# A change to a kernel

A Trainium2 kernel in raw Bass. Each change is traced through the code before it is run; then its result is given, and at the end why.

## The inputs

From the reference program:

~~~python
D_MODEL = 1024
BATCH = 1
SEQ = 256
DEPTH = 1
MIX_WIDTH = D_MODEL
HEAD_DIM = 64
ATTN_WIDTH = MIX_WIDTH // 2
N_ATTN_HEADS = ATTN_WIDTH // HEAD_DIM
CONV_WIDTH = MIX_WIDTH - ATTN_WIDTH
CONV_GROUPS = 8
CONV_KERNEL = 31
MOBA_BLOCK = 256
MOBA_TOPK = 3
Q_CHUNK = 32
N_BUCKETS = 32
MAX_DISTANCE = 1024
FFN_HIDDEN = 2816
FFN_CONV = 3
EPS = 1e-6
NEG = -1e30
kernel_name = "hymba_moba_conformer_convffn_adaln"
_drawn_inputs = setup_inputs
def setup_inputs(seed: int = 0) -> dict:
    key = jax.random.key(seed)
    ks = jax.random.split(key, 20)
    D, F = D_MODEL, FFN_HIDDEN
    n_in = 3 * ATTN_WIDTH + 2 * CONV_WIDTH
    nrm = jax.random.normal
    f32 = jnp.float32
    return {
        "x": nrm(ks[0], (BATCH, SEQ, D), f32),
        "c": nrm(ks[1], (BATCH, D), f32),
        "rel_bias": 0.5 * nrm(ks[2], (N_ATTN_HEADS, N_BUCKETS), f32),
        "ada_w": 0.5 * D ** -0.5 * nrm(ks[3], (DEPTH, D, 6 * D), f32),
        "ada_b": 0.02 * nrm(ks[4], (DEPTH, 6 * D), f32),
        "norm1_g": 1.0 + 0.05 * nrm(ks[5], (DEPTH, D), f32),
        "w_in": D ** -0.5 * nrm(ks[6], (DEPTH, D, n_in), f32),
        "q_norm_g": 1.0 + 0.05 * nrm(ks[7], (DEPTH, HEAD_DIM), f32),
        "k_norm_g": 1.0 + 0.05 * nrm(ks[8], (DEPTH, HEAD_DIM), f32),
        "conv_dw_w": CONV_KERNEL ** -0.5 * nrm(ks[9], (DEPTH, CONV_KERNEL, CONV_WIDTH), f32),
        "conv_dw_b": 0.02 * nrm(ks[10], (DEPTH, CONV_WIDTH), f32),
        "conv_norm_g": 1.0 + 0.05 * nrm(ks[11], (DEPTH, CONV_WIDTH), f32),
        "conv_norm_b": 0.02 * nrm(ks[12], (DEPTH, CONV_WIDTH), f32),
        "w_out": MIX_WIDTH ** -0.5 * nrm(ks[13], (DEPTH, MIX_WIDTH, D), f32),
        "norm2_g": 1.0 + 0.05 * nrm(ks[14], (DEPTH, D), f32),
        "w_up": D ** -0.5 * nrm(ks[15], (DEPTH, D, 2 * F), f32),
        "ffn_dw_w": FFN_CONV ** -0.5 * nrm(ks[16], (DEPTH, FFN_CONV, 2 * F), f32),
        "ffn_dw_b": 0.02 * nrm(ks[17], (DEPTH, 2 * F), f32),
        "w_down": F ** -0.5 * nrm(ks[18], (DEPTH, F, D), f32),
    }
def setup_inputs(seed=0):
    import zlib
    import numpy as np
    out = dict(_drawn_inputs(seed))
    spreads = {}
    factors = {'rel_bias': 2.933,
     'ada_b': 2.775,
     'norm1_g': 6.585,
     'q_norm_g': 8.0,
     'k_norm_g': 8.0,
     'conv_dw_b': 8.0,
     'conv_norm_g': 7.189,
     'conv_norm_b': 29.733,
     'norm2_g': 3.757,
     'ffn_dw_b': 8.0}
    for name, (base, spread) in spreads.items():
        noise = np.random.default_rng([zlib.crc32(name.encode()), seed]).standard_normal(out[name].shape)
        drawn = base * np.exp(spread * noise) if base else spread * noise
        out[name] = __import__('jax').numpy.asarray(drawn.astype(out[name].dtype))
    for name, factor in factors.items():
        out[name] = (out[name] * factor).astype(out[name].dtype)
    return out
~~~

## The kernel

This version passes the check below. Parts that the changes do not touch are left out, as marked.

~~~python
import math
from contextlib import ExitStack
import numpy as np
import concourse.bass as bass
from concourse import mybir
D_MODEL, SEQ = 1024, 256
HEADS, HEAD_DIM = 8, 64
CONV_TAPS, FFN_TAPS = 31, 3
FFN_HIDDEN = 2816
N_BUCKETS, MAX_DISTANCE = 32, 1024
EPS, NEG = 1e-6, -1e30
P = 128
KT = D_MODEL // P
ST = SEQ // P
CT = D_MODEL // 2 // P
FT = FFN_HIDDEN // P
SLOT = 2048
ADA_GROUPS = [(0, 1, 2, 3), (4, 5, 10, 11), (6, 7, 8, 9)]
UP_DOWN = [("up", 0), ("up", 1)]
for _i in range(FT // 2):
# ... lines 21 to 27 stand in the diff
    STREAM.append(_s)
    for _ in range(ADA_AFTER.get(_s, 0)):
        STREAM.append(("ada", _ada))
# ... lines 31 to 37 stand in the diff
RAW, PARTS = 6, 3
COLS = {}
_at = 0
for _name, _n in [("c", KT), ("norm1_g", KT), ("norm2_g", KT), ("sh1_b", KT), ("sc1_b", KT), ("sh2_b", KT),
                  ("sc2_b", KT), ("conv_w", CT * CONV_TAPS), ("conv_b", CT), ("gn_g", CT), ("gn_b", CT),
                  ("ffn_w", 2 * FT * FFN_TAPS), ("ffn_b", 2 * FT), ("q_g", 1), ("k_g", 1)]:
    COLS[_name] = (_at, _n)
    _at += _n
# ... lines 46 to 49 left out
TAPS += [(t, i - LEAD * (t == 3)) for i in range(LEAD, CONV_TAPS) for t in (1, 3)]
TAPS += [(3, i) for i in range(CONV_TAPS - LEAD, CONV_TAPS)]
PAIR_TAPS = (TAPS.index((1, CONV_TAPS - 1)) + 1, len(TAPS))
MULTS = [(t, i) for t in (0, 2) for i in range(CONV_TAPS)]
MULTS_PER_STEP = 7
# ... lines 55 to 62 left out
def hymba_layer(nc, stream, x_t, x_rows, cols_in, ada_b_gates, rel_bias, out):
    f32, f32r = mybir.dt.float32, mybir.dt.float32r
    ALU, ACT = mybir.AluOpType, mybir.ActivationFunctionType
    toeplitz_rows = nc.dram_tensor("toeplitz_rows", [HEADS, 384], f32, kind="Internal").ap()
    ctx = ExitStack()
    with ctx:
# ... lines 69 to 72 left out
        bank = [ctx.enter_context(nc.psum_tensor(f"bank{i}", [P, 512], f32)) for i in range(8)]
# ... lines 74 to 77 left out
        xmod = sb("xmod", [P, KT, SEQ])
        act_hi = sb("act_hi", [P, KT, SEQ], f32r)
        act_lo = sb("act_lo", [P, KT, SEQ], f32r)
        xr = sb("xr", [P, ST, D_MODEL])
# ... lines 82 to 85 left out
        mod_rows = sb("mod_rows", [P, 512])
        scale = sb("scale", [P, 2, KT])
# ... lines 88 to 90 left out
        ident = sb("ident", [P, P])
        ones = sb("ones", [P, P])
# ... lines 93 to 95 left out
        table = sb("table", [HEADS, N_BUCKETS])
        bias_rows = sb("bias_rows", [HEADS, 384])
        bias = sb("bias", [P, HEADS, SEQ])
        glu_gate = sb("glu_gate", [P, 2, SEQ])
        glu = sb("glu", [P, CT, SEQ + CONV_TAPS - 1])
        conv = sb("conv", [P, CT, SEQ])
        gn_stat = sb("gn_stat", [P, ST * 8])
        gn_inv = sb("gn_inv", [P, ST * 8])
        gn_rstd = sb("gn_rstd", [8, SEQ])
        qk = sb("qk", [P, CT, 2 * SEQ])
        qk_sq = gate[:, 0, :].rearrange("p (a b) -> p a b", a=2)
        qk_stat = sb("qk_stat", [P, ST * 16])
        qk_inv = sb("qk_inv", [P, ST * 16])
        qk_rstd = sb("qk_rstd", [16, SEQ])
        q_gain = sb("q_gain", [P, 1])
        v = gate[:, 1, :].rearrange("p (t n) -> p t n", t=ST)
        prob = sb("prob", [P, 3, 384])
        prob_t = sb("prob_t", [P, 2, 384])
        peak = sb("peak", [P, 2 * HEADS])
        npeak = sb("npeak", [P, 2 * HEADS])
        total = sb("total", [P, 2 * HEADS])
        rtotal = sb("rtotal", [P, 2 * HEADS])
        ssq2 = sb("ssq2", [P, 2 * ST])
        half2 = sb("half2", [P, ST])
        diag = sb("diag", [P, ST, P])
        rms2 = sb("rms2", [P, ST])
        rinv2 = sb("rinv2", [P, ST])
        tmp = qk
# ... lines 124 to 134 left out
        ada_used, w_used = sem("ada_used"), sem("w_used")
        hi_done, lo_done = sem("hi_done"), sem("lo_done")
        silu_c_ready, xsq_ready, ssq_ready, rms_ready = (sem(s) for s in ("silu_c_ready", "xsq_ready", "ssq_ready", "rms_ready"))
        mod_done, mod_rows_ready, mod_cols_ready = sem("mod_done"), sem("mod_rows_ready"), sem("mod_cols_ready")
        mod_cols_read = sem("mod_cols_read")
        gate_bc, gate_ready = sem("gate_bc"), sem("gate_ready")
        xn_full, xn_hi, xn_lo = sem("xn_full"), sem("xn_hi"), sem("xn_lo")
        sig_ready, glu_ready = sem("sig_ready"), sem("glu_ready")
        tap, tap_mult, pool_tap = sem("tap"), sem("tap_mult"), sem("pool_tap")
# ... lines 144 to 149 left out
        gn_mean, gn_centred, gn_sq, gn_ssq, gn_std, gn_inverted, gn_turned, gn_rs, gn_bc, gn_scaled, gn_silu, mix_hi, mix_lo = (
            sem(s) for s in ("gn_mean", "gn_centred", "gn_sq", "gn_ssq", "gn_std", "gn_inverted", "gn_turned", "gn_rs", "gn_bc", "gn_scaled",
# ... lines 152 to 157 left out
        out_part, out_ready, stored = sem("out_part"), sem("out_ready"), sem("stored")
# ... lines 159 to 165 left out
            return raw[:, AT[kind, i] % RAW, :]
        def arrived(eng, kind, i):
            n = AT[kind, i]
            eng.wait_ge(raw_ready[n % RAW], 16 * (n // RAW + 1))
        def parts(m):
            return w_hi[:, m % PARTS, :], w_lo[:, m % PARTS, :]
        def tap_prod(n):
            return xmod[:, n % KT, :]
# ... lines 174 to 180 stand in the diff
            sp.dma_start(cols[:, :], cols_in).then_inc(cols_ready, 16)
            for n, (kind, i) in enumerate(STREAM):
                if n >= RAW:
                    k0, i0 = STREAM[n - RAW]
                    if k0 == "ada":
                        sp.wait_ge(ada_used, i0 + 1)
                    else:
                        sp.wait_ge(lo_done, SP_AT[k0, i0] + 1)
# ... lines 189 to 191 left out
                if (kind, i) == ("v", 1):
                    sp.wait_ge(rows_stored, 16)
                    sp.dma_start(bias[:, :, :], bass.AP(toeplitz_rows.tensor, 0, [[1, P], [384, HEADS], [1, SEQ]])
                                 ).then_inc(bias_ready, 16)
                if (kind, i) == ("qk", 3):
# ... lines 197 to 199 left out
            for t in range(ST):
                for n in range(2):
                    sp.wait_ge(out_ready, 2 * t + n + 1)
                    sp.dma_start(out[t, :, n * 512:(n + 1) * 512], xmod[:, 4 * t + 2 * n:4 * t + 2 * n + 2, :].rearrange("p a b -> p (a b)")).then_inc(stored, 16)
            sp.wait_ge(stored, 16 * 2 * ST)
        @block.gpsimd
        def _(pool):
# ... lines 207 to 213 left out
            chained(nc.gpsimd.memset(ones[:, :], 1.0))
            chained(nc.gpsimd.memset(half_mean[:, :], 0.0))
            chained(nc.gpsimd.memset(glu[:, :, 0:CONV_TAPS - 1], 0.0))
            chained(nc.gpsimd.memset(from_group[:, :, :], 0.0))
            chained(nc.gpsimd.memset(to_group[:, :, :], 0.0))
            chained(nc.gpsimd.memset(ident[:, :], 0.0))
# ... lines 220 to 224 left out
            chained(nc.gpsimd.affine_select(out=ident[:, :], in_=ident[:, :], compare_op=ALU.not_equal, fill=1.0,
# ... lines 226 to 232 left out
            for b, lo, hi in bucket_ranges():
                n = hi - lo + 1
                chained(nc.gpsimd.tensor_copy(bias_rows[:, P - 1 + lo:P + hi],
                                              table[:, b:b + 1].to_broadcast([HEADS, n])))
            pool.dma_start(toeplitz_rows, bias_rows[:, :]).then_inc(rows_stored, 16)
            added = 0
            for n, (j, i) in enumerate(MULTS):
# ... lines 240 to 242 left out
                if i >= 2:
                    pool.wait_ge(pool_tap, added)
                nc.gpsimd.tensor_tensor(conv[:, j, :], conv[:, j, :], tap_prod(n), ALU.add).then_inc(pool_tap, 1)
                added += 1
        @block.scalar
        def _(act):
            def split_hi(m):
                if m >= len(SPLIT):
                    return
                arrived(act, *SPLIT[m])
                if m >= PARTS:
                    act.wait_ge(w_used, m - PARTS + 1)
                nc.scalar.activation(w_hi[:, m % PARTS, :], slot(*SPLIT[m]), ACT.Copy).then_inc(hi_done, 1)
# ... lines 256 to 258 left out
            nc.scalar.activation(xmod[:, :, :], xt[:, :, :], ACT.Square).then_inc(xsq_ready, 1)
            act.wait_ge(consts_ready, 1)
            act.wait_ge(ssq_ready, 1)
            nc.scalar.activation(rms[:, :], bank[7][:, 0:SEQ], ACT.Sqrt, scale=1.0 / D_MODEL,
                                 bias=eps[:, :]).then_inc(rms_ready, 1)
            split_hi(0)
            act.wait_ge(xhat_ready, 1)
            act.wait_ge(mod_cols_read, 2)
            for k in range(KT):
                nc.scalar.activation(act_hi[:, k, :], xt[:, k, :], ACT.Identity, scale=scale[:, 0, k:k + 1],
                                     bias=shift[:, 0, k:k + 1]).then_inc(xn_hi, 1)
            split_hi(1)
            def conv_gate(j):
                act.wait_ge(w_used, SP_AT["conv", j] + 1)
# ... lines 273 to 276 left out
            def qk_raw_out(j):
                act.wait_ge(w_used, SP_AT["qk", j] + 1)
                nc.scalar.activation(qk[:, j, :], bank[j % 2][:, :], ACT.Copy).then_inc(qk_raw, 1)
# ... lines 280 to 282 left out
            def after(m):
                kind, i = SPLIT[m]
                if kind == "conv":
                    conv_gate(i)
                elif kind == "qk":
                    qk_raw_out(i)
                    if i == CT - 1:
                        act.wait_ge(qk_ssq, CT)
                        nc.scalar.activation(qk_stat[:, :], bank[6][:, 0:ST * 16], ACT.Sqrt, scale=1.0 / HEAD_DIM,
                                             bias=eps[:, :]).then_inc(qk_std, 1)
            done_mults, sigs = [0], [0]
            def mults(count):
                for n in range(done_mults[0], min(done_mults[0] + count, len(MULTS))):
                    j, i = MULTS[n]
                    if sigs[0] <= j:
                        return
                    w = col("conv_w", j * CONV_TAPS + i)
                    if i == 0:
                        act.wait_ge(glu_ready, j + 1)
                        nc.scalar.activation(conv[:, j, :], glu[:, j, 0:SEQ], ACT.Identity, scale=w,
                                             bias=col("conv_b", j)).then_inc(tap_mult, 1)
                    else:
                        if n >= KT:
                            act.wait_ge(pool_tap, sum(k > 0 for _, k in MULTS[:n - KT + 1]))
                        nc.scalar.activation(tap_prod(n), glu[:, j, i:i + SEQ], ACT.Copy, scale=w).then_inc(tap_mult, 1)
                    done_mults[0] = n + 1
# ... lines 309 to 319 stand in the diff
                    n = 2 * h + t
                    act.wait_ge(peaked, h + 1)
                    nc.scalar.activation(prob[:, h % 3, a:b], prob[:, h % 3, a:b], ACT.Exp, bias=npeak[:, n:n + 1],
                                         accum_out=total[:, n:n + 1]).then_inc(exped, 1)
            def turn_copy(h):
                act.wait_ge(turned, h + 1)
                if h >= 2:
                    act.wait_ge(attended, h - 1)
                nc.scalar.activation(prob_t[:, h % 2, :], bank[2][:, 0:384], ACT.Copy).then_inc(turned_copied, 1)
            def att_hi_part(j):
                act.wait_ge(attended, 2 * j + 2)
                nc.scalar.activation(act_hi[:, j, :], bank[3][:, 0:SEQ], ACT.Copy).then_inc(att_hi, 1)
            def gn_square(g):
                act.wait_ge(gn_centred, g + 1)
# ... lines 334 to 340 stand in the diff
                    act.wait_ge(gn_scaled, j + 1)
                    nc.scalar.activation(xmod[:, CT + j, :], conv[:, j, :], ACT.Silu, bias=col("gn_b", j)).then_inc(gn_silu, 1)
                for j in range(CT):
                    act.wait_ge(gn_silu, j + 1)
                    nc.scalar.activation(act_hi[:, CT + j, :], xmod[:, CT + j, :], ACT.Copy).then_inc(mix_hi, 1)
# ... lines 346 to 368 stand in the diff
                    split_hi(SPLIT_AT_HEAD[h])
            att_hi_part(CT - 1)
            split_hi(SP_AT["up", 1])
            for i in range(2 * ST):
                act.wait_ge(x2_ready, i + 1)
                nc.scalar.activation(xmod[:, 2 * i:2 * i + 2, :].rearrange("p a b -> p (a b)"),
                                     xr[:, i // 2, (i % 2) * 512:(i % 2) * 512 + 512], ACT.Square,
                                     accum_out=ssq2[:, i:i + 1]).then_inc(x2_sq, 1)
                t = i // 2
                if i % 2 == 0:
                    act.wait_ge(x2_sq, i + 1)
                    nc.scalar.activation(half2[:, t:t + 1], ssq2[:, i:i + 1], ACT.Identity, scale=1.0 / D_MODEL,
                                         bias=eps[:, :]).then_inc(x2_half, 1)
                else:
                    act.wait_ge(x2_sq, i + 1)
                    act.wait_ge(x2_half, t + 1)
                    nc.scalar.activation(rms2[:, t:t + 1], ssq2[:, i:i + 1], ACT.Sqrt, scale=1.0 / D_MODEL,
                                         bias=half2[:, t:t + 1]).then_inc(x2_std, 1)
            split_hi(SP_AT["up", 2])
            for k in range(KT):
                act.wait_ge(x2_turned, k - k % 2 + 2)
                nc.scalar.activation(xt[:, k, :], bank[k // 2][:, (k % 2) * SEQ:(k % 2) * SEQ + SEQ], ACT.Identity,
                                     scale=scale[:, 1, k:k + 1], bias=shift[:, 1, k:k + 1]).then_inc(xn2_full, 1)
            def tap_two(t):
                act.wait_ge(w_used, SP_AT["up", t] + 1)
                if t >= 2:
                    act.wait_ge(hidden, t - 1)
                for g in range(2):
                    nc.scalar.activation(ug[:, t % 2, g, :], bank[4 + 2 * (t % 2) + g][:, 0:SEQ], ACT.Identity,
                                         scale=col("ffn_w", (g * FT + t) * FFN_TAPS + 2),
# ... lines 399 to 402 left out
            def hid_high(t):
                act.wait_ge(hidden, t + 1)
                if t >= 4:
                    act.wait_ge(w_used, SP_AT["down", t // 2 - 2] + 1)
                nc.scalar.activation(hid_hi[:, t % 4, :], hid[:, t % 2, :], ACT.Copy).then_inc(hid_hi_ready, 1)
# ... lines 408 to 411 left out
            m0 = SP_AT["up", 0]
            for m in range(m0, len(SPLIT)):
                if m > m0 and SPLIT[m - 1][0] == "up":
                    after_up(SPLIT[m - 1][1])
                if m > m0:
                    split_hi(m + 2)
            gate_out(2)
            gate_out(3)
        @block.vector
        def _(dve):
            def split_lo(m):
                if m >= len(SPLIT):
                    return
                dve.wait_ge(hi_done, m + 1)
                arrived(dve, *SPLIT[m])
                if m >= PARTS:
                    dve.wait_ge(w_used, m - PARTS + 1)
                nc.vector.tensor_tensor(w_lo[:, m % PARTS, :], slot(*SPLIT[m]),
                                        w_hi[:, m % PARTS, :].bitcast(f32), ALU.subtract).then_inc(lo_done, 1)
            dve.wait_ge(rms_ready, 1)
            nc.vector.reciprocal(rinv[:, :], rms[:, :]).then_inc(rinv_ready, 1)
            dve.wait_ge(rinv_ready, 1)
            dve.wait_ge(xt_ready, 16)
            for k in range(KT):
                last = nc.vector.tensor_tensor(xt[:, k, :], xt[:, k, :], rinv[:, :], ALU.mult)
            last.then_inc(xhat_ready, 1)
            nc.vector.tensor_scalar(q_gain[:, :], col("q_g"), HEAD_DIM ** -0.5, None, ALU.mult)
            def xn_low(k):
                dve.wait_ge(xn_full, k + 1)
                dve.wait_ge(xn_hi, k + 1)
                nc.vector.tensor_tensor(act_lo[:, k, :], xmod[:, k, :], act_hi[:, k, :].bitcast(f32),
# ... lines 443 to 451 stand in the diff
                                        cols_of(scale_b).rearrange("p (q j) -> p q j", q=2), ALU.add).then_inc(mod_cols_read, 1)
                dve.wait_ge(mod_cols_read, 2 * which + 1)
                nc.vector.scalar_tensor_tensor(scale[:, which, :], scale[:, which, :], 1.0, cols_of(gain), ALU.add,
                                               ALU.mult).then_inc(mod_cols_read, 1)
                dve.wait_ge(mod_cols_read, 2 * which + 2)
            split_lo(0)
            mod_columns(0, "norm1_g", "sh1_b", "sc1_b")
            dve.wait_ge(xhat_ready, 1)
            for k in range(KT):
                nc.vector.tensor_scalar(xmod[:, k, :], xt[:, k, :], scale[:, 0, k:k + 1], shift[:, 0, k:k + 1],
# ... lines 462 to 465 left out
            split_lo(1)
            done_taps, glus = [0], [0]
            def taps(n):
                for n_tap in range(done_taps[0], min(done_taps[0] + n, len(TAPS))):
# ... lines 470 to 472 left out
                    w = col("conv_w", j * CONV_TAPS + i)
                    if i == 0:
                        dve.wait_ge(glu_ready, j + 1)
                        nc.vector.tensor_scalar(conv[:, j, :], glu[:, j, 0:SEQ], w, col("conv_b", j), ALU.mult,
                                                ALU.add).then_inc(tap, 1)
                    else:
                        dve.wait_ge(tap, TAPS.index((j, i - 1)) + 1)
                        nc.vector.scalar_tensor_tensor(conv[:, j, :], glu[:, j, i:i + SEQ], w, conv[:, j, :],
                                                       ALU.mult, ALU.add).then_inc(tap, 1)
                    done_taps[0] = n_tap + 1
            def after(m):
                kind, j = SPLIT[m]
                if kind == "conv":
                    dve.wait_ge(sig_ready, j + 1)
                    nc.vector.tensor_tensor(glu[:, j, CONV_TAPS - 1:], bank[j % 2][:, SEQ:2 * SEQ],
# ... lines 488 to 490 left out
            for m in range(SP_AT["v", 0] + 1):
                if m >= 1:
                    after(m - 1)
                if m + 2 < SP_AT["v", 1]:
                    split_lo(m + 2)
                elif m == SP_AT["v", 0]:
                    split_lo(m + 1)
                if 2 <= m < SP_AT["v", 0]:
                    taps(TAPS_PER_STEP)
            dve.wait_ge(mod_done, 2)
            dve.wait_ge(gates_b_ready, 16)
            nc.vector.tensor_tensor(gates_b[:, :], bank[2][:, :], gates_b[:, :], ALU.add).then_inc(mod_rows_ready, 1)
            def gn_centre(g):
                dve.wait_ge(gn_mean, g + 1)
                dve.wait_ge(tap, PAIR_TAPS[g])
                dve.wait_ge(pool_tap, (g + 1) * (CONV_TAPS - 1))
                both = conv[:, 2 * g:2 * g + 2, :].rearrange("p a b -> p (a b)")
                nc.vector.tensor_tensor(both, both, bank[GN_BANK[g]][:, :], ALU.subtract).then_inc(gn_centred, 1)
            def gn_scale():
                dve.wait_ge(gn_sq, 2)
                for j in range(CT):
                    dve.wait_ge(gn_bc, j // 2 + 1)
                    half = slice((j % 2) * SEQ, (j % 2) * SEQ + SEQ)
                    nc.vector.scalar_tensor_tensor(conv[:, j, :], conv[:, j, :], col("gn_g", j),
                                                   bank[GN_BANK[j // 2]][:, half], ALU.mult, ALU.mult).then_inc(gn_scaled, 1)
            def mix_low():
                for j in range(CT):
                    dve.wait_ge(mix_hi, j + 1)
                    nc.vector.tensor_tensor(act_lo[:, CT + j, :], xmod[:, CT + j, :], act_hi[:, CT + j, :].bitcast(f32),
                                            ALU.subtract).then_inc(mix_lo, 1)
            def qk_normalise(j):
                dve.wait_ge(qk_bc, j + 1)
                dve.wait_ge(qk_raw, j + 1)
                for part, gain in enumerate((q_gain[:, :], col("k_g"))):
                    cut = slice(part * SEQ, (part + 1) * SEQ)
                    nc.vector.scalar_tensor_tensor(qk[:, j, cut], qk[:, j, cut], gain, bank[j % 2][:, cut], ALU.mult,
                                                   ALU.mult).then_inc(qk_normed, 1)
            dve.wait_ge(qk_std, 1)
            nc.vector.reciprocal(qk_inv[:, :], qk_stat[:, :]).then_inc(qk_inverted, 1)
            taps(4)
            dve.wait_ge(qk_turned, 1)
            nc.vector.tensor_copy(qk_rstd[:, :], bank[6][0:16, SEQ:2 * SEQ]).then_inc(qk_rs, 1)
# ... lines 533 to 546 stand in the diff
                    dve.wait_ge(turned, h - 2)
                for t, (a, b, c) in enumerate(ROWS):
                    n = 2 * h + t
                    nc.vector.tensor_tensor_reduce(prob[:, h % 3, a:b], bank[h % 2][:, a:b], bias[:, h, SEQ - 1 - c::-1],
                                                   1.0, 2 * NEG, ALU.add, ALU.max, peak[:, n:n + 1]).then_inc(biased, 1)
                dve.wait_ge(biased, 2 * h + 2)
                nc.vector.tensor_scalar(npeak[:, 2 * h:2 * h + 2], peak[:, 2 * h:2 * h + 2], -1.0, None,
                                        ALU.mult).then_inc(peaked, 1)
            def normalise(h):
                dve.wait_ge(exped, 2 * h + 2)
                nc.vector.reciprocal(rtotal[:, 2 * h:2 * h + 2], total[:, 2 * h:2 * h + 2]).then_inc(inverted, 1)
                dve.wait_ge(inverted, h + 1)
                for t, (a, b, _) in enumerate(ROWS):
                    n = 2 * h + t
                    last = nc.vector.tensor_scalar(prob[:, h % 3, a:b], prob[:, h % 3, a:b], rtotal[:, n:n + 1], None,
                                                   ALU.mult)
                last.then_inc(normed, 1)
            def att_lo_part(j):
                dve.wait_ge(att_hi, j + 1)
                nc.vector.tensor_tensor(act_lo[:, j, :], bank[3][:, 0:SEQ], act_hi[:, j, :].bitcast(f32),
# ... lines 567 to 580 stand in the diff
                    att_lo_part(h // 2 - 1)
            att_lo_part(CT - 1)
            dve.wait_ge(xr_ready, 16)
            def x2_diagonal(t):
                dve.wait_ge(x2_std, t + 1)
                nc.vector.reciprocal(rinv2[:, t:t + 1], rms2[:, t:t + 1]).then_inc(x2_rs, 1)
                dve.wait_ge(x2_rs, t + 1)
                nc.vector.tensor_scalar(diag[:, t, :], ident[:, :], rinv2[:, t:t + 1], None, ALU.mult).then_inc(x2_diag, 1)
            for i in range(2 * ST):
# ... lines 590 to 592 left out
                dve.wait_ge(gate_ready, n + 1)
# ... lines 594 to 602 left out
            split_lo(SP_AT["up", 1])
# ... lines 604 to 627 left out
            def hid_low(t):
                dve.wait_ge(hid_hi_ready, t + 1)
                if t >= 4:
                    dve.wait_ge(w_used, SP_AT["down", t // 2 - 2] + 1)
                nc.vector.tensor_tensor(hid_lo[:, t % 4, :], hid[:, t % 2, :], hid_hi[:, t % 4, :].bitcast(f32),
                                        ALU.subtract).then_inc(hid_lo_ready, 1)
            m0 = SP_AT["up", 0]
            for m in range(m0, len(SPLIT)):
                if m > m0 and SPLIT[m - 1][0] == "up":
                    after_up(SPLIT[m - 1][1])
                    hid_low(SPLIT[m - 1][1])
                split_lo(m + 2)
            dve.wait_ge(gate_ready, 4)
            for t in range(ST):
                for n in range(2):
# ... lines 643 to 647 left out
                    nc.vector.tensor_tensor(tmp[:, i % 2, :], bank[i][:, :], gate[:, 1, cut], ALU.mult).then_inc(out_part, 1)
                    dve.wait_ge(out_part, i + 1)
                    nc.vector.tensor_tensor(xmod[:, 4 * t + 2 * n:4 * t + 2 * n + 2, :].rearrange("p a b -> p (a b)"),
                                            xr[:, t, cut], tmp[:, i % 2, :], ALU.add).then_inc(out_ready, 1)
        @block.tensor
        def _(pe):
# ... lines 654 to 664 left out
                pe.wait_ge(lo_done, m + 1)
                pe.wait_ge(hi_done, m + 1)
            def ada(n, to):
                arrived(pe, "ada", n)
                k = n % KT
                for q in range(4):
                    last = nc.tensor.matmul(bank[to][32 * q:32 * q + 32, :], silu_c[:, k:k + 1].to_broadcast([P, 32]),
                                            slot("ada", n)[:, 512 * q:512 * q + 512], start=(k == 0), stop=(k == KT - 1))
# ... lines 673 to 679 stand in the diff
                last.then_inc(mod_cols_ready, 1)
            pe.wait_ge(consts_ready, 1)
            pe.wait_ge(xsq_ready, 1)
            for k in range(KT):
                last = nc.tensor.matmul(bank[7][:, 0:SEQ], ones[:, :], xmod[:, k, :], start=(k == 0), stop=(k == KT - 1))
            last.then_inc(ssq_ready, 1)
            pe.wait_ge(silu_c_ready, 1)
            for k in range(KT):
                ada(k, 0)
            ada_end(1)
            pe.wait_ge(mod_rows_ready, 1)
            turn_mod_rows(1)
            def pair(m, to):
                for c in range(2):
                    for k in range(KT):
                        if m == 0 and c == 0:
                            pe.wait_ge(xn_hi, k + 1)
                            pe.wait_ge(xn_lo, k + 1)
                        last = product(bank[to][:, c * SEQ:(c + 1) * SEQ], weights(m, k * 2 * P + c * P, P),
                                       acts(k, 0, SEQ), k == 0, k == KT - 1)
                last.then_inc(w_used, 1)
# ... lines 701 to 707 stand in the diff
            pe.wait_ge(mod_cols_read, 2)
            for j in range(CT):
                m = SP_AT["conv", j]
                ready(m)
                if j >= 2:
                    pe.wait_ge(glu_ready, j - 1)
                pair(m, j % 2)
                later_ada(("conv", j))
            def qk_squares(j):
                pe.wait_ge(qk_sq_ready, j + 1)
                for t in range(ST):
# ... lines 719 to 724 left out
            def qk_turn():
                pe.wait_ge(qk_inverted, 1)
                for t in range(ST):
                    last = nc.tensor.transpose(bank[6][0:16, SEQ + t * P:SEQ + (t + 1) * P],
                                               qk_inv[:, t * 16:(t + 1) * 16], ident[:, :])
                last.then_inc(qk_turned, 1)
            for j in range(CT):
                m = SP_AT["qk", j]
# ... lines 733 to 740 left out
                later_ada(("qk", j))
# ... lines 742 to 748 left out
                    last = nc.tensor.matmul(bank[j % 2][:, part * SEQ:(part + 1) * SEQ], from_group[:, 4 * part + j, :],
                                            qk_rstd[:, :], start=True, stop=True)
                last.then_inc(qk_bc, 1)
            def gn_means(g):
                pe.wait_ge(tap, PAIR_TAPS[g])
                pe.wait_ge(pool_tap, (g + 1) * (CONV_TAPS - 1))
                for c in range(2):
                    last = nc.tensor.matmul(bank[GN_BANK[g]][:, c * SEQ:(c + 1) * SEQ], half_mean[:, :],
# ... lines 757 to 774 stand in the diff
                pe.wait_ge(gn_rs, 1)
                for c in range(CT):
                    last = nc.tensor.matmul(bank[GN_BANK[c // 2]][:, (c % 2) * SEQ:(c % 2) * SEQ + SEQ],
                                            from_group[0:8, c, :], gn_rstd[:, :], start=True, stop=True)
                    if c % 2 == 1:
                        last.then_inc(gn_bc, 1)
            def v_half(i, t):
                m = SP_AT["v", i]
                ready(m)
                for k in range(KT // 2):
                    kk = i * KT // 2 + k
                    last = product(bank[4 + t][:, :], acts(kk, t * P, P), weights(m, k * 512, 512),
                                   kk == 0, kk == KT - 1)
# ... lines 788 to 812 stand in the diff
                if h >= 2:
                    pe.wait_ge(biased, 2 * (h - 1))
                for t, (a, b, _) in enumerate(ROWS):
                    last = nc.tensor.matmul(bank[h % 2][:, a:b], qk[r, j, t * P:(t + 1) * P], qk[r, j, SEQ:SEQ + b - a],
                                            start=True, stop=True)
                last.then_inc(scores, 1)
            def head_turn(h):
                pe.wait_ge(normed, h + 1)
                if h >= 1:
                    pe.wait_ge(turned_copied, h)
                for t in range(3):
                    last = nc.tensor.transpose(bank[2][:, t * P:(t + 1) * P], prob[:, h % 3, t * P:(t + 1) * P],
                                               ident[:, :])
                last.then_inc(turned, 1)
            def head_values(h):
                pe.wait_ge(turned_copied, h + 1)
                r = slice(64 * (h % 2), 64 * (h % 2) + 64)
                if h % 2 == 0 and h >= 2:
                    pe.wait_ge(att_lo, h // 2)
                nc.tensor.matmul(bank[3][r, 0:SEQ], v[:, 0, h * 64:(h + 1) * 64], prob_t[:, h % 2, 0:SEQ],
                                 start=True, stop=False)
# ... lines 834 to 840 stand in the diff
                m, k = SP_AT["out", i // 2], OUT_TILES[i]
                ready(m)
                if k >= CT:
                    pe.wait_ge(mix_lo, k - CT + 1)
                else:
                    pe.wait_ge(att_lo, k + 1)
                for b in banks:
                    t, n = b // 2, b % 2
                    last = product(bank[OUT_BANK + b][:, :], acts(k, t * P, P),
# ... lines 850 to 879 stand in the diff
                last.then_inc(mixed, 1)
            nc.tensor.transpose(bank[3][:, 0:P], ident[:, :], ident[:, :]).then_inc(w_used, 1)
            pe.wait_ge(biased, 2 * HEADS)
            pe.wait_ge(att_lo, CT)
            for t in range(ST):
                pe.wait_ge(x2_diag, t + 1)
                pe.wait_ge(x2_ready, 2 * t + 2)
                for k in range(KT):
                    last = nc.tensor.matmul(bank[k // 2][:, (k % 2) * SEQ + t * P:(k % 2) * SEQ + (t + 1) * P],
                                            xr[:, t, k * P:(k + 1) * P], diag[:, t, :], start=True, stop=True)
                    if t == ST - 1:
                        last.then_inc(x2_turned, 1)
            def up(t):
                m = SP_AT["up", t]
# ... lines 894 to 902 left out
                last.then_inc(w_used, 1)
            def down(i):
                m = SP_AT["down", i]
# ... lines 906 to 908 left out
                order = [(f, b) for f in range(2) for b in range(2 * ST)] if i < FT // 2 - 1 else \
                        [(f, b) for b in range(2 * ST) for f in range(2)]
# ... lines 911 to 918 left out
                if i < FT // 2 - 1:
                    last.then_inc(w_used, 1)
            for kind, i in UP_DOWN:
                (up if kind == "up" else down)(i)
                if kind == "down" and i == FT // 2 - 2:
                    pe.wait_ge(tap0, 2 * (FT - 1))
                    spread_gate(2)
                    spread_gate(3)
def _layout(x, c, rel_bias, ada_w, ada_b, norm1_g, w_in, q_norm_g, k_norm_g, conv_dw_w, conv_dw_b, conv_norm_g,
            conv_norm_b, w_out, norm2_g, w_up, ffn_dw_w, ffn_dw_b, w_down):
# ... lines 929 to 935 left out
    ada = a["ada_w"][0].reshape(KT, P, 12, 512)
    w_in = a["w_in"][0]
    slots = {}
    for g, chunks in enumerate(ADA_GROUPS):
        for k in range(KT):
            slots["ada", g * KT + k] = ada[k][:, list(chunks)].reshape(P, SLOT)
    for j, s in enumerate(pairs(w_in, 16, 12, CT)):
        slots["conv", j] = s
    for j, s in enumerate(pairs(w_in, 0, 4, CT)):
        slots["qk", j] = s
# ... lines 946 to 949 left out
    for j in range(4):
        slots["out", j] = wo[:, OUT_TILES[2 * j:2 * j + 2]].reshape(P, SLOT)
    for t, s in enumerate(pairs(a["w_up"][0], 0, FT, FT)):
        slots["up", t] = s
# ... lines 954 to 958 left out
    parts = {
        "c": by_tile(a["c"][0]), "norm1_g": by_tile(a["norm1_g"][0]), "norm2_g": by_tile(a["norm2_g"][0]),
        "sh1_b": by_tile(b[0]), "sc1_b": by_tile(b[1]), "sh2_b": by_tile(b[3]), "sc2_b": by_tile(b[4]),
        "conv_w": a["conv_dw_w"][0].reshape(CONV_TAPS, CT, P).transpose(2, 1, 0).reshape(P, -1),
# ... lines 963 to 969 left out
    return {
        "stream": stream,
        "x_t": x2.T.reshape(KT, P, SEQ).transpose(1, 0, 2),
        "x_rows": x2.reshape(ST, P, D_MODEL).transpose(1, 0, 2),
# ... lines 974 to 977 left out
def kernel(**inputs):
# ... lines 979 to 986 left out
    out = nc.dram_tensor("out_0", (ST, P, D_MODEL), mybir.dt.float32, kind="ExternalOutput").ap()
# ... lines 988 to 990 left out
~~~

## The check

Each version is built for the chip and then run in the instruction-level simulator with its race detector on. The run must end, and the outputs must be finite and agree with the reference within bounds. A version can fail by a data race, a semaphore race, a deadlock, NaN or inf, wrong values, a read of memory that it has not written, or a refusal by the build. The simulator fills memory that was never written with NaN and refuses most reads of bytes that still belong to an earlier tile. The race detector takes semaphore waits and drains, with what follows from them, as order. Queue order serves between TensorE's matmuls and transposes, except in the row-tile case below; on another engine it does not order a compute instruction's write after an earlier compute instruction's read, whatever the distance. It also counts as data races, when nothing orders them, two engines on one PSUM bank and 32-partition quadrant, reads included; two matmuls from different row tiles of one tiling mode into one bank and quadrant; and two Pool instructions in which different Q7 cores both read or both write the same 16 partitions, the cores being counted from each operand's start partition. A wait on an engine's compute instruction covers its earlier compute instructions. Most reads of SBUF or PSUM bytes last written under another tensor's name are refused, padding included.

## Change 1, to the kernel above

~~~diff
--- before.py
+++ after.py
@@ -21,7 +21,8 @@
     if _i + 1 < FT // 2:
         UP_DOWN += [("up", 2 * _i + 2), ("up", 2 * _i + 3)]
     UP_DOWN += [("down", _i)]
-ADA_AFTER = {("conv", 1): 1, ("conv", 2): 1, ("conv", 3): 1, ("qk", 0): 1, ("qk", 1): 2, ("qk", 2): 2, ("qk", 3): 2}
+ADA_AFTER = {s: 1 for s in [("conv", 1), ("conv", 2), ("conv", 3), ("qk", 0), ("qk", 1), ("qk", 2), ("qk", 3), ("v", 0)]}
+ADA_AT_HEAD = (3, 3, 2)
 STREAM = [("ada", k) for k in range(KT - 1)] + [("conv", 0), ("ada", KT - 1)]
 _ada = KT
 for _s in [("conv", j) for j in range(1, CT)] + [("qk", j) for j in range(CT)] + [("v", 0), ("v", 1)]:
@@ -31,7 +32,7 @@
         _ada += 1
 ADA_LATE = range(_ada, 3 * KT)
 STREAM += [("ada", n) for n in ADA_LATE] + [("out", j) for j in range(4)] + UP_DOWN
-OUT_TILES = [4, 5, 0, 6, 1, 7, 2, 3]
+OUT_TILES = [0, 1, 4, 5, 6, 7, 2, 3]
 SPLIT = [x for x in STREAM if x[0] != "ada"]
 AT = {x: n for n, x in enumerate(STREAM)}
 SP_AT = {x: m for m, x in enumerate(SPLIT)}
@@ -174,7 +175,8 @@
         ROWS = [(0, P, P), (P, 384, 0)]
         GN_BANK = (6, 7)
         OUT_BANK = 4
-        SPLIT_AT_HEAD = {0: SP_AT["out", 1], 1: SP_AT["out", 2], 3: SP_AT["out", 3], 5: SP_AT["up", 0]}
+        SPLIT_AT_HEAD = {2: SP_AT["out", 0], 3: SP_AT["out", 1], 4: SP_AT["out", 2], 5: SP_AT["out", 3],
+                         6: SP_AT["up", 0]}
         block = ctx.enter_context(nc.Block())
         @block.sync
         def _(sp):
@@ -309,11 +311,12 @@
             for m in range(SP_AT["v", 1] + 1):
                 if m >= 1:
                     after(m - 1)
+                mults(MULTS_PER_STEP // 2)
                 if m + 2 < SP_AT["v", 1]:
                     split_hi(m + 2)
                 elif m == SP_AT["v", 0]:
                     split_hi(m + 1)
-                mults(MULTS_PER_STEP)
+                mults(MULTS_PER_STEP - MULTS_PER_STEP // 2)
             mults(len(MULTS))
             def exps(h):
                 for t, (a, b, _) in enumerate(ROWS):
@@ -334,7 +337,7 @@
                 nc.scalar.activation(xmod[:, 2 * g:2 * g + 2, :], conv[:, 2 * g:2 * g + 2, :], ACT.Square).then_inc(gn_sq, 1)
             def gn_deviation():
                 act.wait_ge(gn_ssq, 1)
-                nc.scalar.activation(gn_stat[:, :], bank[2][:, 0:ST * 8], ACT.Sqrt, scale=1.0 / 64,
+                nc.scalar.activation(gn_stat[:, :], bank[6][:, 0:ST * 8], ACT.Sqrt, scale=1.0 / 64,
                                      bias=eps[:, :]).then_inc(gn_std, 1)
             def gn_swish():
                 for j in range(CT):
@@ -346,23 +349,26 @@
             def gate_out(n):
                 act.wait_ge(gate_bc, n + 1)
                 nc.scalar.activation(gate[:, n // 2, (n % 2) * 512:(n % 2) * 512 + 512],
-                                     bank[4 + n % 2][:, :], ACT.Copy).then_inc(gate_ready, 1)
-            act.wait_ge(pool_tap, 2 * (CONV_TAPS - 1))
-            gn_square(0)
-            gn_square(1)
-            gn_deviation()
+                                     bank[4 if n < 2 else 2 + n][:, :], ACT.Copy).then_inc(gate_ready, 1)
             act.wait_ge(w_used, SP_AT["v", 1] + 1)
             for t in range(ST):
                 nc.scalar.activation(v[:, t, :], bank[4 + t][:, :], ACT.Copy).then_inc(v_ready, 1)
-            split_hi(SP_AT["out", 0])
-            gn_swish()
             exps(0)
-            gate_out(0)
-            gate_out(1)
             for h in range(HEADS):
                 if h + 1 < HEADS:
                     exps(h + 1)
                 turn_copy(h)
+                if h == 0:
+                    act.wait_ge(pool_tap, 2 * (CONV_TAPS - 1))
+                    gn_square(0)
+                    gn_square(1)
+                elif h == 1:
+                    gate_out(0)
+                    gn_deviation()
+                elif h == 2:
+                    gate_out(1)
+                elif h == 3:
+                    gn_swish()
                 if h % 2 == 0 and h >= 2:
                     att_hi_part(h // 2 - 1)
                 if h in SPLIT_AT_HEAD:
@@ -443,9 +449,9 @@
                                         ALU.subtract).then_inc(xn_lo, 1)
             def mod_columns(which, gain, shift_b, scale_b):
                 dve.wait_ge(mod_done, 1 + 2 * which)
-                nc.vector.tensor_copy(mod_rows[:, :], bank[0 if which == 0 else 3][:, :]).then_inc(mod_rows_ready, 1)
+                nc.vector.tensor_copy(mod_rows[:, :], bank[0 if which == 0 else 5][:, :]).then_inc(mod_rows_ready, 1)
                 dve.wait_ge(mod_cols_ready, which + 1)
-                turned_rows = bank[1 if which == 0 else 3][:, :].rearrange("p (j q r) -> p q j r", j=4, q=4)
+                turned_rows = bank[1 if which == 0 else 4][:, :].rearrange("p (j q r) -> p q j r", j=4, q=4)
                 nc.vector.tensor_tensor(shift[:, which, :].rearrange("p (q j) -> p q j", q=2), turned_rows[:, 0:2, :, 0],
                                         cols_of(shift_b).rearrange("p (q j) -> p q j", q=2), ALU.add)
                 nc.vector.tensor_tensor(scale[:, which, :].rearrange("p (q j) -> p q j", q=2), turned_rows[:, 2:4, :, 0],
@@ -533,14 +539,8 @@
             taps(len(TAPS))
             qk_normalise(0)
             qk_normalise(1)
-            gn_centre(0)
-            gn_centre(1)
             qk_normalise(2)
             qk_normalise(3)
-            dve.wait_ge(gn_std, 1)
-            nc.vector.reciprocal(gn_inv[:, :], gn_stat[:, :]).then_inc(gn_inverted, 1)
-            dve.wait_ge(gn_turned, 1)
-            nc.vector.tensor_copy(gn_rstd[:, :], bank[2][0:8, SEQ:2 * SEQ]).then_inc(gn_rs, 1)
             def add_bias(h):
                 dve.wait_ge(scores, h + 1)
                 if h >= 3:
@@ -567,14 +567,22 @@
                                         ALU.subtract).then_inc(att_lo, 1)
             dve.wait_ge(bias_ready, 16)
             add_bias(0)
-            gn_scale()
-            split_lo(SP_AT["out", 0])
-            mod_columns(1, "norm2_g", "sh2_b", "sc2_b")
-            mix_low()
+            gn_centre(0)
+            gn_centre(1)
             for h in range(HEADS):
                 normalise(h)
                 if h + 1 < HEADS:
                     add_bias(h + 1)
+                if h == 2:
+                    dve.wait_ge(gn_std, 1)
+                    nc.vector.reciprocal(gn_inv[:, :], gn_stat[:, :]).then_inc(gn_inverted, 1)
+                elif h == 3:
+                    dve.wait_ge(gn_turned, 1)
+                    nc.vector.tensor_copy(gn_rstd[:, :], bank[6][0:8, SEQ:2 * SEQ]).then_inc(gn_rs, 1)
+                    mod_columns(1, "norm2_g", "sh2_b", "sc2_b")
+                    gn_scale()
+                elif h == 4:
+                    mix_low()
                 if h - 1 in SPLIT_AT_HEAD:
                     split_lo(SPLIT_AT_HEAD[h - 1])
                 if h % 2 == 0 and h >= 2:
@@ -673,7 +681,7 @@
                 last.then_inc(ada_used, 1)
             def ada_end(groups):
                 pe.wait_ge(ada_used, groups * KT)
-                nc.tensor.transpose(bank[6 if groups < 3 else 2][:, SEQ:SEQ + P], ident[:, :], ident[:, :]).then_inc(mod_done, 1)
+                nc.tensor.transpose(bank[7 if groups > 1 else 6][:, SEQ:SEQ + P], ident[:, :], ident[:, :]).then_inc(mod_done, 1)
             def turn_mod_rows(to):
                 for j in range(4):
                     last = nc.tensor.transpose(bank[to][:, j * P:(j + 1) * P], mod_rows[:, j * P:(j + 1) * P], ident[:, :])
@@ -701,7 +709,7 @@
             ada_at = [KT]
             def later_ada(after):
                 for _ in range(ADA_AFTER.get(after, 0)):
-                    ada(ada_at[0], 1 + ada_at[0] // KT)
+                    ada(ada_at[0], 2)
                     ada_at[0] += 1
                     if ada_at[0] == 2 * KT:
                         ada_end(2)
@@ -757,18 +765,17 @@
                                             conv[:, 2 * g + c, :], start=True, stop=True)
                 last.then_inc(gn_mean, 1)
             def gn_squares():
-                pe.wait_ge(mod_rows_ready, 2)
                 for c in range(CT):
                     pe.wait_ge(gn_sq, c // 2 + 1)
                     for t in range(ST):
                         a = t * 8 + 2 * c
-                        last = nc.tensor.matmul(bank[2][:, a:a + 2], xmod[:, c, t * P:(t + 1) * P],
+                        last = nc.tensor.matmul(bank[6][:, a:a + 2], xmod[:, c, t * P:(t + 1) * P],
                                                 to_group[:, 0, 0:2], start=True, stop=True)
                 last.then_inc(gn_ssq, 1)
             def gn_turn():
                 pe.wait_ge(gn_inverted, 1)
                 for t in range(ST):
-                    last = nc.tensor.transpose(bank[2][0:8, SEQ + t * P:SEQ + (t + 1) * P], gn_inv[:, t * 8:(t + 1) * 8],
+                    last = nc.tensor.transpose(bank[6][0:8, SEQ + t * P:SEQ + (t + 1) * P], gn_inv[:, t * 8:(t + 1) * 8],
                                                ident[:, :])
                 last.then_inc(gn_turned, 1)
             def gn_spread():
@@ -788,25 +795,19 @@
                 return last
             def late_ada(n):
                 for _ in range(n):
-                    ada(ada_at[0], 3)
+                    ada(ada_at[0], 5)
                     ada_at[0] += 1
             v_half(0, 0)
             qk_squares(CT - 1)
             v_half(0, 1).then_inc(w_used, 1)
-            late_ada(2)
+            later_ada(("v", 0))
             qk_turn()
             qk_spread(0)
             qk_spread(1)
-            gn_means(0)
-            gn_means(1)
             v_half(1, 0)
-            late_ada(1)
             qk_spread(2)
             qk_spread(3)
-            gn_squares()
-            late_ada(1)
             v_half(1, 1).then_inc(w_used, 1)
-            gn_turn()
             def head_scores(h):
                 j, r = h // 2, slice(64 * (h % 2), 64 * (h % 2) + 64)
                 pe.wait_ge(qk_normed, max(2 * (j + 1), 2 * CT if h < 2 else 0))
@@ -834,7 +835,7 @@
                 nc.tensor.matmul(bank[3][r, P:SEQ], v[:, 1, h * 64:(h + 1) * 64], prob_t[:, h % 2, SEQ:384],
                                  start=False, stop=True).then_inc(attended, 1)
             def spread_gate(n):
-                nc.tensor.matmul(bank[4 + n % 2][:, :], ones[32 * n:32 * n + 1, :],
+                nc.tensor.matmul(bank[4 if n < 2 else 2 + n][:, :], ones[32 * n:32 * n + 1, :],
                                  gates_b[32 * n:32 * n + 1, :], start=True, stop=True,
                                  tile_position=(32 * n, 0)).then_inc(gate_bc, 1)
             def out_part(i, banks=range(2 * ST)):
@@ -850,30 +851,45 @@
                                    weights(m, (i % 2) * D_MODEL + n * 512, 512), i == 0, i == KT - 1)
                 return last
             head_scores(0)
-            gn_spread()
-            late_ada(2)
-            ada_end(3)
+            gn_means(0)
+            gn_means(1)
             pe.wait_ge(v_ready, ST)
-            spread_gate(0)
-            spread_gate(1)
             for h in range(HEADS):
                 if h + 1 < HEADS:
                     head_scores(h + 1)
-                if h == 0:
-                    pe.wait_ge(mod_rows_ready, 3)
-                    turn_mod_rows(3)
                 head_turn(h)
                 if h == 0:
+                    spread_gate(0)
+                elif h == 1:
+                    gn_squares()
+                elif h == 2:
+                    pe.wait_ge(gate_ready, 1)
+                    spread_gate(1)
+                elif h == 3:
+                    pe.wait_ge(mod_rows_ready, 3)
+                    pe.wait_ge(gate_ready, 2)
+                    turn_mod_rows(4)
+                    gn_spread()
+                elif h == 4:
                     pe.wait_ge(mod_cols_read, 4)
-                    pe.wait_ge(gate_ready, 2)
                     pe.wait_ge(gn_scaled, CT)
-                elif h < HEADS - 1:
-                    last = out_part(h - 1)
-                    if h % 2 == 0:
-                        last.then_inc(w_used, 1)
+                    out_part(0)
+                elif h == 5:
+                    out_part(1).then_inc(w_used, 1)
+                    out_part(2)
+                elif h == 6:
+                    out_part(3).then_inc(w_used, 1)
+                    out_part(4)
                 else:
+                    out_part(5).then_inc(w_used, 1)
                     out_part(6, [0, 1])
+                if h < len(ADA_AT_HEAD):
+                    late_ada(ADA_AT_HEAD[h])
+                    if h == len(ADA_AT_HEAD) - 1:
+                        ada_end(3)
                 head_values(h)
+                if h == 2:
+                    gn_turn()
             out_part(6, [2, 3])
             for b in range(2 * ST):
                 last = out_part(7, [b])
~~~

### Trace

1. Hunks, in order.
 - ADA_AFTER, ADA_AT_HEAD: one ada step after each of conv 1-3, qk 0-3 and v 0; 3+3+2 more inside heads.
 - OUT_TILES: new order of the eight k tiles.
 - SPLIT_AT_HEAD: out 0..3 and up 0 at heads 2..6.
 - Scalar `mults`: 3 before the split, 4 after.
 - `gn_deviation`: reads bank 6 instead of 2.
 - `gate_out`, Scalar head loop: gates 0 and 1 through bank 4; gn work moves to heads 0, 1 and 3.
 - `mod_columns(1)`: row copy from bank 5, turned rows from bank 4.
 - Vector: `gn_centre` after `add_bias(0)`; the rest of gn, mod_columns and mix_low at heads 2-4.
 - `ada_end`: groups 2 and 3 write bank 7.
 - `later_ada` uses bank 2, `late_ada` bank 5; gn_squares and gn_turn use bank 6; a wait on `mod_rows_ready` 2 is dropped.
 - TensorE head loop rebuilt; `spread_gate` banks 4, 4, 4, 5.

2. Stream counts. ada 0..7 come first; eight later ones are 8..15, so `_ada` ends at 16 and ADA_LATE is 16..23. Heads consume 16-18, 19-21, 22-23. Positions: v0 23, ada15 24, v1 25, ada16..23 at 26..33, out0..3 at 34..37, up0 38, up1 39. SPLIT: v1 is 9, out0 10, out3 13, up0 14. Slot reuse at distance 6: ada15 needs ada12, ada18 needs ada14, ada19 needs v0 split (lo_done 9), ada21 needs v1 split (lo_done 10), out0 needs ada18 and up1 needs ada23. Each consumer is issued before the dependent one is needed. TensorE consumes ada in the same order, 8 after conv 1 to 15 after v 0, where `ada_at[0] == 2 * KT` calls `ada_end(2)`.

3. Split mults. At Scalar m=0, `sigs[0] <= j` returns at once. At m=1, `conv_gate(0)` precedes `mults(3)`, which waits `glu_ready` 1. Could Vector be stuck behind a split not yet issued? Vector reaches `after(0)` after `split_lo(2)`, which needs hi_done 3, given at Scalar m=0. For j=2 (n=31, about m=5), glu_ready 3 comes from Vector m=3, which needs splits up to index 4, issued at Scalar m=2. Pool feeds on tap_mult, not on TensorE. The first product overwrites xmod; w_used 1 follows `xn_lo` 8, so xn_low's reads are finished. No cycle.

4. Bank 2. ada 8..15 accumulate there, start at n=8, stop at n=15, with no other bank 2 write between. Vector adds gates_b after mod_done 2. Is the dropped wait missed? The next bank 2 write is `head_turn(0)`, after `pe.wait_ge(normed, h + 1)`; that Vector instruction follows the gates_b add, so both the read and the gates_b data for `spread_gate(0)` are covered. Vector's wait for mod_done 2 follows `split_lo(9)`, so TensorE can reach `ada_end(2)`.

5. Bank 7. The ada_end(2) write follows the Scalar rms read, through xn_hi. gn_means(1) overwrites it on the same queue. ada_end(3) falls at head 2; gn_centre(1)'s read precedes gn_sq 2, which gn_squares awaited at head 1. gn_spread writes later and gn_scale reads after gn_bc. Closed.

6. Bank 6. gn_means(0) follows head_scores(0), which waits qk_normed 2*CT = 8, later on Vector than the qk_rstd copy. gn_squares waits gn_sq 1 and 2, which follow the gn_centre reads. It fills columns t*8+2c..+1, that is 0..15, exactly what gn_deviation reads. gn_turn waits gn_inverted (after gn_std), gn_spread waits `gn_rs`. Every reader is separated from the next write.

7. Banks 4 and 5. `pe.wait_ge(v_ready, ST)` clears v. spread_gate(0) uses row tile 0 and spread_gate(1) row tile 32, both into bank 4. The Trainium skill's PSUM page warns that different row tiles may not write one bank at the same time. Does only queue order hold them apart? `pe.wait_ge(gate_ready, 1)` at head 2 is met by a Scalar copy that itself waited gate_bc 1, so they are ordered. turn_mod_rows(4) waits gate_ready 2. Bank 5 receives only ada 16..23, so nothing clears its accumulation bits during heads 0-2; Vector's copy precedes mod_rows_ready 3. out_part(0) at head 4 starts banks 4..7 after mod_cols_read 4 and gn_scaled 4; gate reads were awaited at head 3. From then until the last out_part no other write reaches 4..7.

8. Counts. mod_done gets 1, 2, 3; mod_columns(1) waits 3. mod_rows_ready 3 is its copy; TensorE then turns, giving mod_cols_ready 2. mod_cols_read reaches 4. Each semaphore has one incrementing engine here.

9. Heads 0 and 1 by hand. Vector: add_bias(0), gn_centre, normalise(0), add_bias(1). Scalar: exps(0), exps(1), turn_copy(0), gn_square. TensorE head 0: turn, spread_gate(0), three ada, values(0). Head 1: gn_squares waits gn_sq 2, which depends on turned 1 and gn_centred 2, both earlier. gate_out(0) has gate_bc 1; gn_deviation has gn_ssq before TensorE waits for turned_copied 2, which precedes it on Scalar.

10. Head 2. TensorE values(2) needs att_lo 1. Vector first waits gn_std (Scalar head 1), then att_hi 1. Scalar runs exps(3), turn_copy(2), gate_out(1) with gate_bc 2 already issued before values(2), then att_hi_part(0) with attended 2. gn_turn follows gn_inverted, which Vector gives before att_lo. All met.

11. Heads 3 and 4. Vector head 3: gn_turned is from head 2; gn_rs comes before mod_columns, so TensorE's turn then gn_spread both proceed. Scalar gn_swish waits gn_scaled after turn_copy(3). split_lo(10) meets hi_done 11 from Scalar head 2. Head 4: out_part(0), tile 0, needs att_lo 1 and lo_done 11; values(4) needs att_lo 2, after mix_low (mix_hi from Scalar head 3) and split_lo(11). Met.

12. Heads 5-7. w_used is 10 after v1, then 11, 12, 13 from out_part(1), (3), (5). split_hi(13) needs 11, up0 needs 12, up1 needs 13. Tiles 4..7 need mix_lo 1..4; out_part(6), tile 2, needs att_lo 3, given in Vector head 6; tile 3 needs 4, after the last values. lo_done for 12 and 13 arrives in Vector heads 5 and 6, before TensorE heads 6 and 7 need them. No cycle.

13. SBUF reuse. gate_out(0) overwrites qk_sq; Scalar already waited qk_ssq CT. gn_square overwrites products after pool_tap 60. gn_scale overwrites conv after gn_sq 2. act_hi's upper half is rewritten after w_used 10, and act_lo after mix_hi, so v reads are past. mod_rows is rewritten after mod_cols_ready 1. OUT_TILES remains a permutation, and `_layout` packs w_out with that list, so weights match acts.

14. Nothing found. The riskiest new access is spread_gate(1) into bank 4 from another row tile, closed by `pe.wait_ge(gate_ready, 1)`. The semaphore graph of the head loop closes by hand. Some unchanged lines, such as the body of `out_part`, are partly left out, which leaves a small doubt. The forecast is a pass.

Verdict before the run: it passes the check (chance of passing: 88 in 100).

### Result

The version passed the check.

## Why change 1 passed

A near version failed with a data race:

~~~text
PsumBankConflict: PSUM bank conflict (core 0): PE WRITE(bank7) and the earlier Activation READ(bank7) both use PSUM bank 7, partitions 0-31, and nothing orders them: the earlier instruction is Activation instruction #3 and engine PE is only synchronized with Activation instructions through #2.
Prior Instruction I-481 : ACT Activation wait:S[ssq_ready]>=1 out=[dt.float32@rms_set:[[256, 128], [1, 256]]] in=[dt.float32@bank7_set:[[512, 128], [1, 256]], dt.float32@eps_set:[[1, 128], [1, 1]], 0.0009765625, 0] func=ActivationFunctionType.Sqrt  update:S[rms_ready]++1
[cut]
~~~

From that version to this one:

~~~diff
--- before.py
+++ after.py
@@ -682,5 +682,5 @@
             def ada_end(groups):
                 pe.wait_ge(ada_used, groups * KT)
-                nc.tensor.transpose(bank[7 if groups < 3 else 4][:, SEQ:SEQ + P], ident[:, :], ident[:, :]).then_inc(mod_done, 1)
+                nc.tensor.transpose(bank[7 if groups > 1 else 6][:, SEQ:SEQ + P], ident[:, :], ident[:, :]).then_inc(mod_done, 1)
             def turn_mod_rows(to):
                 for j in range(4):
~~~

The delicate place is the marker transpose in `ada_end`, which now moves partly into bank 7. Scalar's `Sqrt` into `rms` reads `bank[7][:, 0:SEQ]`. `ada_end(1)` runs before any TensorE wait that covers that read: `silu_c_ready` and the ada waits do not. The line `bank[7 if groups > 1 else 6]` keeps `ada_end(1)` in bank 6, where no other engine has a pending access.

`ada_end(2)` may use bank 7. `pair` first waits `xn_hi`, incremented by Scalar instructions issued after the `Sqrt`, and by the check's rule such a wait covers earlier instructions. `ada_end(3)` runs at head 2, after `gn_squares` waited `gn_sq` 2 at head 1; the Scalar squares follow `gn_centred`, so `gn_centre(1)`'s bank 7 read is finished.

The near version had `7 if groups < 3 else 4`, which put `ada_end(1)` in bank 7. Its message names that bank, the Activation `Sqrt` I-481 (#3), and says PE is synchronized only through #2. The rule is the check's, and the message's: two engines on one bank and quadrant need order, reads included. Different columns do not help.

The same near line put `ada_end(3)` in bank 4 after `spread_gate(1)`, with no wait for `gate_out(1)`: likely a second race, which the printed message does not report.

On a chip. No chip run of this version is shown, and a pass in the simulator leaves that open.

The trace in hindsight. The forecast was right. Step 5 decided it: "The ada_end(2) write follows the Scalar rms read, through xn_hi", with `ada_end(3)` closed through `gn_sq` 2. It did not say why `ada_end(1)` stays out of bank 7, though step 1 recorded that only "groups 2 and 3 write bank 7". One statement of the trace is false: step 14 says that the body of `out_part` is partly left out, but all its lines are printed in the kernel. Step 3's words on what Pool waits for rest on left-out lines. The pass settles that doubt for the simulator. The access that step 14 called riskiest, `spread_gate(1)` into bank 4, was truly ordered by `gate_ready` 1; the near run broke elsewhere, in bank 7.

To carry over. When a helper called several times gets a new PSUM bank, check each call separately: for each, find the last access to that bank by another engine and a wait, already passed on TensorE, that covers it, whichever columns are touched.
